# Regrouping the per-chunk ScalarE casts, VectorE remainders and modulation sums in the front phase of the layer kernel (`h_chunk`)

A Trainium2 kernel in Tile, reviewed for correctness before it was run.

## The reference

~~~python
import math
import jax, jax.numpy as jnp
from jax import lax
import numpy as np
D_MODEL = 1024
BATCH = 1
SEQ = 1024
DEPTH = 1
ML_H = 4
ML_HD = D_MODEL // 8
ML_W = ML_H * ML_HD
ML_CONV = 4
ML_CHUNK = 64
ATT_H = 8
ATT_KV = 2
ATT_HD = 64
ATT_W = ATT_H * ATT_HD
WINDOW = 128
ATT_BLOCK = WINDOW
ROPE_THETA = 10000.0
MIX_W = ML_W + ATT_W
IN_COLS = 4 * ML_W + 2 * ML_H + ATT_W + 2 * ATT_KV * ATT_HD
D_FF = 2816
FFN_CONV = 3
N_MOD = 6
RMS_EPS = 1e-6
kernel_name = "hybrid_mlstm_swa_convffn_layer"
def rms_norm(x, g):
    xf = x.astype(jnp.float32)
    y = xf * lax.rsqrt(jnp.mean(xf * xf, axis=-1, keepdims=True) + RMS_EPS)
    return (y * g.astype(jnp.float32)).astype(x.dtype)
def causal_dwconv(x, w, b):
    k_len, ch = w.shape
    y = lax.conv_general_dilated(
        x, w[:, None, :].astype(x.dtype), window_strides=(1,),
        padding=((k_len - 1, 0),), dimension_numbers=("NWC", "WIO", "NWC"),
        feature_group_count=ch)
    return y + b.astype(x.dtype)
def rope(x, pos):
    half = x.shape[-1] // 2
    inv = ROPE_THETA ** (-jnp.arange(half, dtype=jnp.float32) / half)
    ang = pos.astype(jnp.float32)[:, None] * inv[None, :]
    cos = jnp.cos(ang)[None, :, None, :]
    sin = jnp.sin(ang)[None, :, None, :]
    xf = x.astype(jnp.float32)
    x1, x2 = xf[..., :half], xf[..., half:]
    return jnp.concatenate([x1 * cos - x2 * sin, x2 * cos + x1 * sin], axis=-1)
def sliding_window_attention(q, k, v, sinks):
    B, S, H, D = q.shape
    G = k.shape[2]
    R = H // G
    nb = S // ATT_BLOCK
    qb = q.reshape(B, nb, ATT_BLOCK, G, R, D)
    kb = k.reshape(B, nb, ATT_BLOCK, G, D)
    vb = v.reshape(B, nb, ATT_BLOCK, G, D)
    pad = ((0, 0), (1, 0), (0, 0), (0, 0), (0, 0))
    kband = jnp.concatenate([jnp.pad(kb, pad)[:, :-1], kb], axis=2)
    vband = jnp.concatenate([jnp.pad(vb, pad)[:, :-1], vb], axis=2)
    s = jnp.einsum('bnqgrd,bnkgd->bngrqk', qb, kband) * (1.0 / math.sqrt(D))
    qi = jnp.arange(ATT_BLOCK)[:, None] + ATT_BLOCK
    kj = jnp.arange(2 * ATT_BLOCK)[None, :]
    rel = qi - kj
    band = (rel >= 0) & (rel < WINDOW)
    kpos = jnp.arange(nb)[:, None, None] * ATT_BLOCK + kj[None] - ATT_BLOCK
    valid = band[None] & (kpos >= 0)
    s = jnp.where(valid[None, :, None, None], s, -jnp.inf)
    sk = sinks.astype(jnp.float32).reshape(G, R)[None, None, :, :, None, None]
    m = jnp.maximum(jnp.max(s, axis=-1, keepdims=True), sk)
    p = jnp.exp(s - m)
    denom = jnp.sum(p, axis=-1, keepdims=True) + jnp.exp(sk - m)
    p = p / denom
    o = jnp.einsum('bngrqk,bnkgd->bnqgrd', p, vband)
    return o.reshape(B, S, H, D)
def mlstm_chunkwise(q, k, v, i_pre, logf):
    B, S, H, D = q.shape
    L = ML_CHUNK
    nc = S // L
    to_c = lambda t: t.reshape(B, nc, L, H, D).transpose(1, 0, 3, 2, 4)
    to_cg = lambda t: t.reshape(B, nc, L, H).transpose(1, 0, 3, 2)
    causal = jnp.tril(jnp.ones((L, L), dtype=bool))
    def step(carry, xs):
        C, n, m = carry
        qc, kc, vc, ic, fc = xs
        b = jnp.cumsum(fc, axis=-1)
        dmat = jnp.where(causal, b[..., :, None] - b[..., None, :] + ic[..., None, :], -jnp.inf)
        m_inter = b + m[..., None]
        m_t = jnp.maximum(m_inter, jnp.max(dmat, axis=-1))
        w_inter = jnp.exp(m_inter - m_t)
        sqk = jnp.einsum('bhtd,bhsd->bhts', qc, kc) * jnp.exp(dmat - m_t[..., None])
        num = jnp.einsum('bhts,bhsd->bhtd', sqk, vc) + \
            w_inter[..., None] * jnp.einsum('bhvk,bhtk->bhtv', C, qc)
        den = jnp.sum(sqk, axis=-1) + w_inter * jnp.einsum('bhk,bhtk->bht', n, qc)
        h = num / jnp.maximum(jnp.abs(den), jnp.exp(-m_t))[..., None]
        b_last = b[..., -1]
        g = b_last[..., None] - b + ic
        m_new = jnp.maximum(b_last + m, jnp.max(g, axis=-1))
        decay = jnp.exp(b_last + m - m_new)
        ws = jnp.exp(g - m_new[..., None])
        C_new = decay[..., None, None] * C + jnp.einsum('bhsv,bhsk->bhvk', vc * ws[..., None], kc)
        n_new = decay[..., None] * n + jnp.einsum('bhs,bhsk->bhk', ws, kc)
        return (C_new, n_new, m_new), h
    init = (jnp.zeros((B, H, D, D), jnp.float32), jnp.zeros((B, H, D), jnp.float32),
            jnp.zeros((B, H), jnp.float32))
    _, hs = lax.scan(step, init, (to_c(q), to_c(k), to_c(v), to_cg(i_pre), to_cg(logf)))
    return hs.transpose(1, 0, 3, 2, 4).reshape(B, S, H, D)
def token_mixer(h, w_in, ml_conv_w, ml_conv_b, ml_i_b, ml_f_b, ml_norm_g,
                attn_sinks, attn_norm_g, w_out):
    B, S, _ = h.shape
    proj = h @ w_in
    cuts = [2 * ML_W, 3 * ML_W, 4 * ML_W, 4 * ML_W + 2 * ML_H, 4 * ML_W + 2 * ML_H + ATT_W]
    qk_ml, v_ml, o_ml, gates, q_at, kv_at = jnp.split(proj, cuts, axis=-1)
    qk_ml = jax.nn.silu(causal_dwconv(qk_ml, ml_conv_w, ml_conv_b)).astype(jnp.float32)
    q_ml = qk_ml[..., :ML_W].reshape(B, S, ML_H, ML_HD)
    k_ml = qk_ml[..., ML_W:].reshape(B, S, ML_H, ML_HD) * (1.0 / math.sqrt(ML_HD))
    v_ml = v_ml.astype(jnp.float32).reshape(B, S, ML_H, ML_HD)
    gates = gates.astype(jnp.float32)
    i_pre = gates[..., :ML_H] + ml_i_b.astype(jnp.float32)
    logf = jax.nn.log_sigmoid(gates[..., ML_H:] + ml_f_b.astype(jnp.float32))
    h_ml = mlstm_chunkwise(q_ml, k_ml, v_ml, i_pre, logf)
    h_ml = rms_norm(h_ml, ml_norm_g)
    h_ml = h_ml * jax.nn.sigmoid(o_ml.astype(jnp.float32).reshape(B, S, ML_H, ML_HD))
    h_ml = h_ml.reshape(B, S, ML_W).astype(h.dtype)
    pos = jnp.arange(S)
    q_at = rope(q_at.reshape(B, S, ATT_H, ATT_HD), pos)
    k_at = rope(kv_at[..., :ATT_KV * ATT_HD].reshape(B, S, ATT_KV, ATT_HD), pos)
    v_at = kv_at[..., ATT_KV * ATT_HD:].astype(jnp.float32).reshape(B, S, ATT_KV, ATT_HD)
    o_at = sliding_window_attention(q_at, k_at, v_at, attn_sinks).reshape(B, S, ATT_W)
    o_at = rms_norm(o_at, attn_norm_g).astype(h.dtype)
    return jnp.concatenate([h_ml, o_at], axis=-1) @ w_out
def conv_ffn(h, w_up, conv_w, conv_b, w_down):
    u = causal_dwconv(h @ w_up, conv_w, conv_b)
    g, val = u[..., :D_FF], u[..., D_FF:]
    return (jax.nn.gelu(g, approximate=True) * val) @ w_down
def setup_inputs(seed: int = 0) -> dict:
    key = jax.random.key(seed)
    ks = jax.random.split(key, 24)
    f32 = jnp.float32
    nrm = lambda k, shp, s: jax.random.normal(k, shp, f32) * s
    gain = lambda k, shp: 1.0 + 0.05 * jax.random.normal(k, shp, f32)
    L = DEPTH
    f_bias = jnp.linspace(3.0, 6.0, ML_H, dtype=f32)[None, :] + nrm(ks[7], (L, ML_H), 0.1)
    return {
        "x": nrm(ks[0], (BATCH, SEQ, D_MODEL), 1.0),
        "c": nrm(ks[1], (BATCH, D_MODEL), 1.0),
        "w_ada": nrm(ks[2], (L, D_MODEL, N_MOD * D_MODEL), 0.5 * D_MODEL ** -0.5),
        "b_ada": nrm(ks[3], (L, N_MOD * D_MODEL), 0.02),
        "pre_mix_g": gain(ks[4], (L, D_MODEL)),
        "w_in": nrm(ks[5], (L, D_MODEL, IN_COLS), D_MODEL ** -0.5),
        "ml_conv_w": nrm(ks[6], (L, ML_CONV, 2 * ML_W), ML_CONV ** -0.5),
        "ml_conv_b": nrm(ks[8], (L, 2 * ML_W), 0.02),
        "ml_i_b": nrm(ks[9], (L, ML_H), 0.1),
        "ml_f_b": f_bias,
        "ml_norm_g": gain(ks[10], (L, ML_H, ML_HD)),
        "attn_sinks": nrm(ks[11], (L, ATT_H), 1.0),
        "attn_norm_g": gain(ks[12], (L, ATT_W)),
        "w_out": nrm(ks[13], (L, MIX_W, D_MODEL), MIX_W ** -0.5),
        "post_mix_g": gain(ks[14], (L, D_MODEL)),
        "pre_ffn_g": gain(ks[15], (L, D_MODEL)),
        "w_up": nrm(ks[16], (L, D_MODEL, 2 * D_FF), D_MODEL ** -0.5),
        "ffn_conv_w": nrm(ks[17], (L, FFN_CONV, 2 * D_FF), FFN_CONV ** -0.5),
        "ffn_conv_b": nrm(ks[18], (L, 2 * D_FF), 0.02),
        "w_down": nrm(ks[19], (L, D_FF, D_MODEL), D_FF ** -0.5),
        "post_ffn_g": gain(ks[20], (L, D_MODEL)),
    }
def reference(x, c, w_ada, b_ada, pre_mix_g, w_in, ml_conv_w, ml_conv_b, ml_i_b,
              ml_f_b, ml_norm_g, attn_sinks, attn_norm_g, w_out, post_mix_g,
              pre_ffn_g, w_up, ffn_conv_w, ffn_conv_b, w_down, post_ffn_g):
    c_act = jax.nn.silu(c)
    for l in range(DEPTH):
        mod = c_act @ w_ada[l] + b_ada[l]
        sh1, sc1, g1, sh2, sc2, g2 = [t[:, None, :] for t in jnp.split(mod, N_MOD, axis=-1)]
        h = rms_norm(x, pre_mix_g[l]) * (1.0 + sc1) + sh1
        y = token_mixer(h, w_in[l], ml_conv_w[l], ml_conv_b[l], ml_i_b[l], ml_f_b[l],
                        ml_norm_g[l], attn_sinks[l], attn_norm_g[l], w_out[l])
        x = x + g1 * rms_norm(y, post_mix_g[l])
        h = rms_norm(x, pre_ffn_g[l]) * (1.0 + sc2) + sh2
        y = conv_ffn(h, w_up[l], ffn_conv_w[l], ffn_conv_b[l], w_down[l])
        x = x + g2 * rms_norm(y, post_ffn_g[l])
    return x
_drawn_inputs = setup_inputs
def setup_inputs(seed=0):
    import zlib
    import numpy as np
    out = dict(_drawn_inputs(seed))
    spreads = {}
    factors = {'pre_mix_g': 3.941,
     'ml_conv_b': 64.0,
     'ml_i_b': 200.0,
     'ml_norm_g': 7.908,
     'attn_sinks': 22.9,
     'attn_norm_g': 4.366,
     'post_mix_g': 4.058,
     'pre_ffn_g': 2.942,
     'ffn_conv_b': 7.449,
     'post_ffn_g': 4.208}
    for name, (base, spread) in spreads.items():
        noise = np.random.default_rng([zlib.crc32(name.encode()), seed]).standard_normal(out[name].shape)
        drawn = base * np.exp(spread * noise) if base else spread * noise
        out[name] = __import__('jax').numpy.asarray(drawn.astype(out[name].dtype))
    for name, factor in factors.items():
        out[name] = (out[name] * factor).astype(out[name].dtype)
    return out
~~~

## The kernel before

This version passed the check below.

Parts that the change does not touch are left out, as marked.

~~~python
import math
from contextlib import ExitStack
import numpy as np
import concourse.bass as bass
import concourse.tile as tile
from concourse import mybir
from concourse._compat import with_exitstack
F32 = mybir.dt.float32
F32R = mybir.dt.float32r
AF = mybir.ActivationFunctionType
ALU = mybir.AluOpType
AX = mybir.AxisListType
PSUM = bass.MemoryType.PSUM
DRAM = bass.MemoryType.DRAM
P = 128
D = 1024
S = 1024
NB = S // P
KD = D // P
ML_H = 4
HD = 128
ATT_H = 8
DFF = 2816
NFF = DFF // P
EPS = 1e-6
NEG = -1e30
C_BADA = 0
C_PREMIX = C_BADA + 48
C_PREFFN = C_PREMIX + 8
C_POSTMIX = C_PREFFN + 8
C_POSTFFN = C_POSTMIX + 8
C_MIXG = C_POSTFFN + 8
C_MLCW = C_MIXG + 8
C_MLCB = C_MLCW + 32
C_FCW = C_MLCB + 8
C_FCB = C_FCW + 3 * 2 * NFF
NCOL = C_FCB + 2 * NFF
K_ID = 0
K_COS = K_ID + 128
K_SIN = K_COS + 256
NCONST = K_SIN + 256
VG = 264
VW = HD + 2
ATT0 = ML_H * VW
MIXC = ATT0 + 512
@with_exitstack
def layer_kernel(
# ... lines 48 to 61 left out
    out: bass.AP,
    dbg=None,
):
    nc = tc.nc
    V, A, G, T = nc.vector, nc.scalar, nc.gpsimd, nc.tensor
# ... lines 67 to 79 left out
    cp = ctx.enter_context(tc.tile_pool(name="const", bufs=1))
    drp = ctx.enter_context(tc.tile_pool(name="scratch", bufs=1, space=DRAM))
    ident = cp.tile([P, P], F32, name="ident")
    cv = cp.tile([P, NCOL], F32, name="cv")
    rw = cp.tile([P, 16], F32, name="rw")
    ones = cp.tile([P, P], F32, name="ones")
    neghalf = cp.tile([P, 8], F32, name="neghalf")
    mod = cp.tile([P, 48], F32, name="mod")
    gains = cp.tile([P, 4, 8], F32, name="gains")
    nsink = cp.tile([P, 8], F32, name="nsink")
    g_mix, g_ffn, p_mix, p_ffn = (gains[:, i, :] for i in range(4))
    g_dram = drp.tile([2, D], F32, name="g_dram")
    u_dram = drp.tile([2, 32, P], F32, name="u_dram")
    x1_dram = drp.tile([S, D], F32, name="x1_dram")
    hp = ctx.enter_context(tc.tile_pool(name="hT", bufs=1))
    mixp = ctx.enter_context(tc.tile_pool(name="mix", bufs=1))
    wp = ctx.enter_context(tc.tile_pool(name="w", bufs=1))
    px = ctx.enter_context(tc.tile_pool(name="psum_x", bufs=1, space=PSUM))
    adap = tc.alloc_tile_pool(name="ada", bufs=1, side="right")
    py = tc.alloc_tile_pool(name="psum_y", bufs=1, space=PSUM)
    mm = lambda name: px.tile([P, 512], F32, tag="mm", bufs=2, name=name)
    pB = lambda name: px.tile([P, 512], F32, tag="B", bufs=2, name=name)
    pA = lambda name: py.tile([P, 512], F32, tag="A", bufs=2, name=name)
    pC = lambda name: py.tile([P, 512], F32, tag="C", bufs=2, name=name)
    def block_tile(b, name):
        return mixp.tile([P, MIXC], F32, tag=f"mix{b}", name=name)
    def transposed_pair(i, name):
        return tuple(hp.tile([P, KD, 512], F32R, tag=f"{part}{i}", name=f"{name}{part}{i}") for part in ("hi", "lo"))
    def w_raw(name):
        return wp.tile([P, 4 * VG], F32, tag="raw", bufs=3, name=name)
    def w_pair(name):
        return tuple(wp.tile([P, 4 * VG], F32R, tag=part, bufs=3, name=f"{name}{part}") for part in ("hi", "lo"))
    rests = {}
    def w_unit(src, w, name, engs=(V,), dst=None):
        raw = w_raw(f"{name}raw")
        nc.sync.dma_start(raw[:, :w], src)
        hi, lo = (dst or w_pair)(name)
        n = w // len(engs)
        for i, eng in enumerate(engs):
            s = slice(i * n, (i + 1) * n)
            rests[name] = split(hi[:, s], lo[:, s], raw[:, s], eng)[1]
        return hi, lo
    cb = adap.tile([P, D], F32, name="cb")
    ubk = adap.tile([P, 4 + S], F32, name="ubk")
    yp = tc.alloc_tile_pool(name="first_qk", bufs=1, side="right")
    ap0 = tc.alloc_tile_pool(name="start", bufs=1, side="right")
    xT = ap0.tile([P, KD, S], F32, name="xT")
    ch8, th8 = (ap0.tile([KD, P], F32, name=n) for n in ("ch8", "th8"))
    eps = ap0.tile([P, 1], F32, name="eps")
    V.memset(ones, 1.0)
    V.memset(neghalf, -0.5)
    V.memset(eps, EPS)
    def ada_load(j, w):
        nc.sync.dma_start(w, w_ada[j * P : (j + 1) * P, :])
        return w
    def ada_sum(j, w):
        return V.scalar_tensor_tensor(w, w, 0.5, cb, op0=ALU.mult, op1=ALU.mult, accum_out=mod[:, j : j + 1])
    def behind(dma, mm_):
        tc.add_manual_dep(dma.ins, mm_.ins.name, mybir.DependencyInfo(mybir.DependencyClass.Sync, mybir.DependencyReason.DATA), reason="load in step")
    def order(later, earlier):
        tc.add_manual_dep(later.ins, earlier.ins.name, mybir.DependencyInfo(mybir.DependencyClass.NoSync, mybir.DependencyReason.DATA), reason="order")
    def mod_shift(part, k0, k1):
        s = slice(8 * part + k0, 8 * part + k1)
        V.tensor_tensor(mod[:, s], mod[:, s], cv[:, C_BADA + 8 * part + k0 : C_BADA + 8 * part + k1], op=ALU.add)
    def mod_gain(dst, part, base, k0, k1, plus):
        mod_shift(part, k0, k1)
        V.scalar_tensor_tensor(
            dst[:, k0:k1], mod[:, 8 * part + k0 : 8 * part + k1], plus,
            cv[:, base + k0 : base + k1], op0=ALU.add, op1=ALU.mult,
        )
    units = []
    NU = 22
    def ensure(n):
        while len(units) < min(n, NU):
            u = len(units)
            if u in (4, 5):
                units.append(w_unit(w_vg[u - 4], 4 * VG, f"w{u}"))
            else:
                units.append(w_unit(w_in[u if u < 4 else u - 2], 1024, f"w{u}"))
    front = tc.manual_schedule()
    front.__enter__()
    hT = [transposed_pair(i, "hT") for i in range(2)]
    ssq = cp.tile([P, NB], F32, name="ssq")
    rst = cp.tile([P, NB], F32, name="rst")
    gb = cp.tile([P, KD], F32, name="gb")
    sqs = [block_tile(i, f"sq{i}")[:, :D] for i in (0, 1, 3)]
    acc = block_tile(2, "acc")[:, :D]
    def x_load(k):
        nc.sync.dma_start(xT[:, k, :], xt[k * P : (k + 1) * P, :])
    def ada_tile(k, i, j):
        if k % 4 == 0:
            return ap0.tile([P, D], F32, tag=f"w{i}", name=f"ada{j}")
        return block_tile((4, 6, 0)[k % 4 - 1] + i, f"ada{j}")[:, :D]
    adas = {}
    def ada_pair(k, which=(0, 1)):
        for i in which:
            j = (8 + k, k)[i]
            adas[j] = ada_load(j, ada_tile(k, i, j))
    first = []
    def first_load(u, i):
        if len(first) <= u:
            raw = w_raw(f"w{u}raw")
            units.append(w_pair(f"w{u}"))
            first.append((raw, *units[u]))
        c = slice(512 * i, 512 * (i + 1))
        nc.sync.dma_start(first[u][0][:, c], w_in[u][:, c])
    def first_split(u, i):
        raw, hi, lo = (t[:, 512 * i : 512 * (i + 1)] for t in first[u])
        return lambda: A.copy(hi, raw), lambda: V.tensor_tensor(lo, raw, f(hi), op=ALU.subtract)
    nc.scalar.dma_start(ch8, c.rearrange("o (k m) -> (o k) m", k=KD))
    x_load(0)
    nc.sync.dma_start(ident, consts[:, K_ID : K_ID + P])
    for k in range(1, KD):
        x_load(k)
    ada_pair(0, (0,))
    nc.sync.dma_start(cv, cols)
    ada_pair(0, (1,))
    first_load(0, 0)
    ada_pair(1, (0,))
    first_load(1, 0)
    ada_pair(1, (1,))
    first_load(0, 1)
    first_load(1, 1)
    ada_pair(2)
    nc.sync.dma_start(rw, rows.to_broadcast([P, 16]))
    def shift_gain(k):
        c = slice(k, k + 1)
        V.tensor_tensor(mod[:, c], mod[:, c], cv[:, C_BADA + k : C_BADA + k + 1], op=ALU.add)
        V.scalar_tensor_tensor(g_mix[:, c], mod[:, 8 + k : 9 + k], cv[:, C_PREMIX + k : C_PREMIX + k + 1], gb[:, c], op0=ALU.mult, op1=ALU.add)
    halves_ = [slice(512 * t, 512 * (t + 1)) for t in range(2)]
    def h_scale(k, ts, r):
        V.scalar_tensor_tensor(xT[:, k, ts], xT[:, k, ts], g_mix[:, k : k + 1], r, op0=ALU.mult, op1=ALU.mult)
    def h_part(k, t):
        hk = xT[:, k, halves_[t]]
        hi, lo = (part[:, k, :] for part in hT[t])
        sh = mod[:, k : k + 1]
        return (
            lambda: A.activation(hi, hk, AF.Identity, bias=sh),
            lambda: V.scalar_tensor_tensor(lo, hk, sh, f(hi), op0=ALU.add, op1=ALU.subtract),
        )
    def x_square(k, ts):
        A.activation((acc if k == 0 else sqs[k % 3])[:, ts], xT[:, k, ts], AF.Square)
    def x_add(k, ts):
        V.tensor_tensor(acc[:, ts], acc[:, ts], sqs[k % 3][:, ts], op=ALU.add)
    whole = slice(0, S)
    warm = pC("warm")
    x_square(0, whole)
    A.activation(th8, ch8, AF.Tanh, scale=0.5)
    V.scalar_tensor_tensor(ch8, th8, 1.0, ch8, op0=ALU.add, op1=ALU.mult)
    cbs = []
    for h in range(2):
        cbs.append((mm, pB)[h](f"cb{h}"))
        for i in range(4):
            k = 4 * h + i
            T.matmul(cbs[h][:, i * P : (i + 1) * P], ident[:KD, k : k + 1].to_broadcast([KD, P]), ch8, start=True, stop=True)
    for i in range(13):
        T.matmul(warm[:, :P], ones, ones, start=True, stop=True)
    x_square(1, whole)
    x_add(1, whole)
    for k in range(2, KD - 1):
        x_square(k, whole)
        x_add(k, whole)
        if k in (3, 4):
            h = k - 3
            A.copy(cb[:, 512 * h : 512 * (h + 1)], cbs[h])
    k = KD - 1
    for t in range(2):
        x_square(k, halves_[t])
    for t in range(2):
        x_add(k, halves_[t])
        pss = pA(f"ss{t}")
        bs = slice(4 * t, 4 * t + 4)
        for b in range(4 * t, 4 * t + 4):
            T.matmul(pss[:, b : b + 1], acc[:, b * P : (b + 1) * P], ones[:, 0:1], start=True, stop=True)
        A.activation(rst[:, bs], pss[:, bs], AF.Identity, bias=eps, scale=1.0 / D)
        G.tensor_tensor(rst[:, bs], rst[:, bs], neghalf[:, bs], op=ALU.pow)
    ada_pair(3)
    rbc = block_tile(3, "rbc")[:, :D]
    rbs = [p("rb") for p in (mm, pB)]
    for b in range(NB):
        T.matmul(rbs[b // 4][:, b % 4 * P : (b % 4 + 1) * P], rst[:, b : b + 1].to_broadcast([P, P]), ident, start=True, stop=True)
    for i in range(5):
        T.matmul(warm[:, :P], ones, ones, start=True, stop=True)
    V.scalar_tensor_tensor(gb, cv[:, C_BADA + 8 : C_BADA + 16], 1.0, cv[:, C_PREMIX : C_PREMIX + 8], op0=ALU.add, op1=ALU.mult)
    def ada_sums(k):
        for j in (8 + k, k):
            ada_sum(j, adas[j])
            yield
        shift_gain(k)
    for _ in ada_sums(0):
        pass
    second_sums = ada_sums(1)
    next(second_sums)
    w0, w1 = first_split(0, 0), first_split(1, 0)
    w0[0]()
    h0, h1 = h_part(0, 0), h_part(0, 1)
    h_scale(0, halves_[0], rbs[0])
    h0[0]()
    w0[1]()
    h0[1]()
    A.copy(rbc[:, :512], rbs[0])
    w1[0]()
    w1[1]()
    h_scale(0, halves_[1], rbs[1])
    h1[0]()
    h1[1]()
    A.copy(rbc[:, 512:], rbs[1])
    for _ in second_sums:
        pass
    def h_chunk(k):
        if k and k + 3 < KD:
            ada_pair(k + 3)
        sums = ada_sums(k + 2) if k + 2 < KD else iter(())
        if k + 1 < KD:
            h_scale(k + 1, whole, rbc)
            for t in range(2):
                cast, rest = h_part(k + 1, t)
                cast()
                next(sums, None)
                rest()
        next(sums, None)
        if k == 0:
            for u in range(2):
                for do in first_split(u, 1):
                    do()
        ensure({1: 3, 3: 4}.get(k, 0))
    ada_left = list(range(16, 48))
    def ada_bg(pool, after=None):
        j = ada_left.pop(0)
        did = ada_sum(j, ada_load(j, pool.tile([P, D], F32, tag="w", bufs=2, name=f"ada{j}")))
        if after is not None:
            order(did, after)
    ends = {}
    def token_group(u, n, evac):
        (h0, l0), (h1, l1) = units[u], units[u + 1]
        uh = [h0[:, : 4 * n].rearrange("p (k n) -> p k n", k=4), h1[:, : 4 * n].rearrange("p (k n) -> p k n", k=4)]
        ul = [l0[:, : 4 * n].rearrange("p (k n) -> p k n", k=4), l1[:, : 4 * n].rearrange("p (k n) -> p k n", k=4)]
        pairs = [(b, h) for p in (0, NB - 2) for h in range(2) for b in (p, p + 1)]
        todo = pairs[:4] + [(b, h) for b in range(2, NB - 2) for h in range(2)] + pairs[4:]
        tiles = {}
        for b, h in todo:
            hi, lo = hT[b // 4]
            ts = slice((b % 4) * P, (b % 4 + 1) * P)
            if b not in tiles:
                tiles[b] = mm(f"tg{u}_{b}")
            ps = tiles[b]
            for k in range(4 * h, 4 * h + 4):
                ends[u, b] = mm3(ps[:, :n], hi[:, k, ts], lo[:, k, ts], uh[h][:, k % 4, :], ul[h][:, k % 4, :], k == 0, k == KD - 1)
            if h:
                evac(b, ps)
    pkv = [p(f"kv{i}") for i in range(2) for p in (pA, pC)]
    pv = [p(f"v{i}") for i in range(2) for p in (mm, pB)]
    def passes(k):
        if k == 0:
            return [(n, b) for t in range(2) for n in range(2) for b in range(4 * t, 4 * t + 4)]
        return [(n, b) for n in ((0, 1) if k < KD - 1 else (1, 0)) for b in range(NB)]
    for k in range(KD):
        h_chunk(k)
        for n, b in passes(k):
                hi, lo = hT[b // 4]
                ts = slice((b % 4) * P, (b % 4 + 1) * P)
                uh, ul = (part[:, (k % 4) * 256 : (k % 4 + 1) * 256] for part in units[2 * (k // 4) + n])
                ps = (pkv, pv)[n][b // 2][:, 256 * (b % 2) : 256 * (b % 2 + 1)]
                mm3(ps, hi[:, k, ts], lo[:, k, ts], uh, ul, k == 0 and b % 2 == 0, k == KD - 1 and b % 2 == 1)
    V.tensor_scalar(nsink, rw[:, 8:16], -1.0, None, op0=ALU.mult)
    front.__exit__(None, None, None)
    ap0.release()
    mix = [block_tile(b, f"mix{b}") for b in range(NB)]
    vscale = 0.25 / math.sqrt(HD)
    def mix_v(b):
        return mix[b][:, :ATT0].rearrange("p (h v) -> p h v", h=ML_H)
    def mix_chunk(b, k):
        return mix_v(b)[:, k, :HD] if k < ML_H else mix[b][:, ATT0 + (k - ML_H) * P : ATT0 + (k - ML_H + 1) * P]
    ap_ = tc.alloc_tile_pool(name="att", bufs=1, side="right")
    khi = ap_.tile([P, S], F32R, name="khi")
    klo = ap_.tile([P, S], F32R, name="klo")
    vat = ap_.tile([P, NB, 2, 65], F32, name="vat")
    G.memset(vat[:, :, :, 64:65], 1.0)
    trig = ap_.tile([P, 2, NB, 32], F32, name="trig")
    nc.scalar.dma_start(trig.rearrange("p t b f -> p (t b f)"), consts[:, K_COS:])
    cos, sin = trig[:, 0], trig[:, 1]
    gates = cp.tile([P, 64], F32, name="gates")
    def rope(dst, src, b, nh):
        cb_ = cos[:, b, :].unsqueeze(1).unsqueeze(1).to_broadcast([P, nh, 2, 32])
        sb_ = sin[:, b, :].unsqueeze(1).to_broadcast([P, nh, 32])
        ta = ap_.tile([P, 256], F32, tag="ra", bufs=2, name=f"ra{b}_{nh}")
        tb = ap_.tile([P, 256], F32, tag="rb", bufs=2, name=f"rb{b}_{nh}")
        ta = ta[:, : nh * 64].rearrange("p (h t f) -> p h t f", h=nh, t=2)
        tb = tb[:, : nh * 64].rearrange("p (h t f) -> p h t f", h=nh, t=2)
        V.tensor_tensor(ta, src, cb_, op=ALU.mult)
        V.tensor_tensor(tb[:, :, 0, :], src[:, :, 1, :], sb_, op=ALU.mult)
        V.tensor_tensor(tb[:, :, 1, :], src[:, :, 0, :], sb_, op=ALU.mult)
        G.tensor_tensor(dst[:, :, 0, :], ta[:, :, 0, :], tb[:, :, 0, :], op=ALU.subtract)
        G.tensor_tensor(dst[:, :, 1, :], ta[:, :, 1, :], tb[:, :, 1, :], op=ALU.add)
    krs = {}
    def k_turn(b):
        ps = pkv[b // 2][:, 256 * (b % 2) : 256 * (b % 2 + 1)]
        kr = krs[b] = ap_.tile([P, 256], F32, tag="qr", bufs=2, name=f"kr{b}")
        rope(kr[:, :P].rearrange("p (h t f) -> p h t f", h=2, t=2),
             ps[:, :P].rearrange("p (h t f) -> p h t f", h=2, t=2), b, 2)
        A.copy(vat[:, b, :, :64], ps[:, P : 2 * P].rearrange("p (v d) -> p v d", v=2))
    def k_split(b):
        pk = pB(f"pk{b}")
        T.transpose(pk[:, :P], krs[b][:, :P], ident)
        ts = slice(b * P, (b + 1) * P)
        split(khi[:, ts], klo[:, ts], pk[:, :P])
    later = ap_.tile([P, P], F32, name="later")
    G.memset(later, 1.0)
    G.affine_select(later, later, pattern=[[1, P]], compare_op=ALU.is_ge, fill=0.0, base=-1, channel_multiplier=-1)
    rsta = cp.tile([P, NB], F32, name="rsta")
    marks = []
    def att_front(gi, b, ps):
        qr = ap_.tile([P, 256], F32, tag="qr", bufs=2, name=f"qr{gi}_{b}")
        rope(qr.rearrange("p (h t f) -> p h t f", h=4, t=2),
             ps[:, :256].rearrange("p (h t f) -> p h t f", h=4, t=2), b, 4)
        pq = pB(f"pq{gi}_{b}")
        for i in range(2):
            T.transpose(pq[:, i * P : (i + 1) * P], qr[:, i * P : (i + 1) * P], ident)
        qhi = ap_.tile([P, 256], F32R, tag="qhi", bufs=2, name=f"qhi{gi}_{b}")
        qlo = ap_.tile([P, 256], F32R, tag="qlo", bufs=2, name=f"qlo{gi}_{b}")
        A.activation(qhi, pq[:, :256], AF.Copy, scale=0.125)
        marks.append(V.scalar_tensor_tensor(qlo, pq[:, :256], 0.125, f(qhi), op0=ALU.mult, op1=ALU.subtract))
        ngm = ap_.tile([P, 4], F32, tag="ngm", bufs=3, name=f"ngm{gi}_{b}")
        mx = ap_.tile([P, 4], F32, tag="mx", bufs=3, name=f"mx{gi}_{b}")
        es = ap_.tile([P, 4], F32, tag="es", bufs=4, name=f"es{gi}_{b}")
        sinks = rw[:, 8:16].rearrange("p (v j) -> p j v", v=2)[:, 2 * gi : 2 * gi + 2, :]
        nsk = nsink.rearrange("p (v j) -> p j v", v=2)[:, 2 * gi : 2 * gi + 2, :]
        sm = ap_.tile([P, 4, P], F32, tag="sm", bufs=4, name=f"sm{gi}_{b}")
        kn = P if b == 0 else 2 * P
        ks = slice((b + 1) * P - kn, (b + 1) * P)
        pss = [pA(f"s{gi}_{b}_{v}")[:, : 2 * kn].rearrange("p (j k) -> p j k", j=2) for v in range(2)]
        for i in range(2):
            for n, (qt, kt) in enumerate(((qhi, khi), (qhi, klo), (qlo, khi))):
                for v in range(2):
                    r = slice(64 * v, 64 * v + 64)
                    T.matmul(pss[v][:, i, :], qt[r, i * P : (i + 1) * P], kt[r, ks], start=n == 0, stop=n == 2)
        smv = sm.rearrange("p (j v) k -> p v j k", v=2)
        for v in range(2):
            si = smv[:, v]
            if b == 0:
                A.copy(si, pss[v])
                G.affine_select(si, si, pattern=[[0, 2], [-1, P]], compare_op=ALU.is_ge, fill=NEG, base=0, channel_multiplier=1)
            else:
                A.copy(si, pss[v][:, :, P:])
                V.copy_predicated(si, bc(later.bitcast(mybir.dt.uint32), 1, [P, 2, P]), pss[v][:, :, :P])
        V.tensor_reduce(mx, sm, axis=AX.X, op=ALU.max)
        V.scalar_tensor_tensor(ngm.rearrange("p (j v) -> p j v", v=2), mx.rearrange("p (j v) -> p j v", v=2), -1.0, nsk, op0=ALU.mult, op1=ALU.min)
        for i in range(4):
            A.activation(sm[:, i, :], sm[:, i, :], AF.Exp, bias=ngm[:, i : i + 1])
        V.tensor_tensor(es.rearrange("p (j v) -> p j v", v=2), ngm.rearrange("p (j v) -> p j v", v=2), sinks, op=ALU.add)
        A.activation(es, es, AF.Exp)
        return sm, es
    def att_back(gi, b, sm, den):
        pt = pB(f"pt{gi}_{b}").rearrange("p (a b) -> p a b", a=4)
        for i in range(4):
            T.transpose(pt[:, i, :], sm[:, i, :], ident)
        pT = ap_.tile([P, 4, P], F32, tag="pT", bufs=4, name=f"pT{gi}_{b}")
        A.copy(pT, pt)
        pTs = [(pT, vat[:, max(b - 1, 0)])]
        if b:
            pN = ap_.tile([P, 4, P], F32, tag="pT", bufs=4, name=f"pN{gi}_{b}")
            G.affine_select(pN, pT, pattern=[[0, 4], [1, P]], compare_op=ALU.is_ge, fill=0.0, base=0, channel_multiplier=-1)
            G.affine_select(pT, pT, pattern=[[0, 4], [-1, P]], compare_op=ALU.is_ge, fill=0.0, base=-1, channel_multiplier=1)
            pTs.insert(0, (pN, vat[:, b]))
        po = pC(f"po{gi}_{b}")[:, :260].rearrange("p (j v d) -> p j v d", j=2, v=2)
        for i in range(4):
            for n, (pt_, va) in enumerate(pTs):
                T.matmul(po[:, i // 2, i % 2, :], pt_[:, i, :], va[:, i % 2, :], start=n == 0, stop=n == len(pTs) - 1)
        V.tensor_tensor(den.rearrange("p (j v) -> p j v", v=2), den.rearrange("p (j v) -> p j v", v=2), po[:, :, :, 64], op=ALU.add)
        V.reciprocal(den, den)
        V.tensor_tensor(
            mix[b][:, ATT0:].rearrange("p (v g j d) -> p g v j d", v=2, g=2, j=2)[:, gi],
            po.rearrange("p j v d -> p v j d")[:, :, :, :64],
            bc(den.rearrange("p (j v) -> p v j", v=2), 3, [P, 2, 2, 64]),
            op=ALU.mult,
        )
        if gi == 1:
            sq = ap_.tile([P, 4, P], F32, tag="sm", bufs=4, name=f"asq{b}")
            A.activation(sq.rearrange("p a b -> p (a b)"), mix[b][:, ATT0:], AF.Square, accum_out=ssq[:, b : b + 1])
            rstd_of(rsta[:, b : b + 1], ssq[:, b : b + 1], 512)
            G.tensor_scalar(mix[b][:, ATT0:], mix[b][:, ATT0:], rsta[:, b : b + 1], 0.0, op0=ALU.mult, op1=ALU.add)
    def v_evac(b, p, ps):
        A.activation(mix_v(b)[:, 2 * p : 2 * p + 2, :HD], ps.rearrange("p (h v) -> p h v", h=2), AF.Copy, scale=vscale)
    second = tc.manual_schedule(engines={mybir.EngineType.DVE})
    second.__enter__()
    ensure(6)
    for b in range(NB):
        v_evac(b, 1, pv[b // 2][:, 256 * (b % 2) : 256 * (b % 2 + 1)])
    def v_gates(b, ps):
        v_evac(b, 0, ps[:, :256])
        A.copy(gates.rearrange("p (g b) -> p g b", g=8)[:, :, b], ps[:, 256:264])
        if b + 2 < NB:
            k_turn(b + 2)
        k_split(b)
        if b == 6:
            ensure(8)
        ada_bg(ap_)
        if b == 3:
            ensure(7)
    for b in range(NB):
        G.memset(mix_v(b)[:, :, HD : HD + 1], vscale)
    k_turn(0)
    k_turn(1)
    token_group(4, VG, v_gates)
    V.tensor_tensor(gates.rearrange("p (g b) -> p g b", g=8), gates.rearrange("p (g b) -> p g b", g=8), bc(rw[:, 0:8], 2, [P, 8, NB]), op=ALU.add)
    ensure(8)
    second.__exit__(None, None, None)
    rows_ = []
    def att_group(u, gi):
# ... lines 489 to 503 left out
    gcol = cp.tile([P, 4, 32], F32, name="gcol")
    gt_ = yp.tile([P, D], F32, tag="yk", name="gate_rows")
    R = 32
# ... lines 507 to 513 left out
    A.activation(tA, tA, AF.Exp)
    V.tensor_scalar(tB, tA, 2.0, None, op0=ALU.add)
    V.reciprocal(tB, tB)
    V.tensor_tensor(tA, tA, tB, op=ALU.mult)
    V.tensor_tensor(tB, tA, tA, op=ALU.mult)
    V.tensor_scalar(tC, tB, 1.0 / 17.0, None, op0=ALU.mult)
    for n in (15, 13, 11, 9, 7, 5, 3):
        V.scalar_tensor_tensor(tC, tC, 1.0 / n, tB, op0=ALU.add, op1=ALU.mult)
    V.scalar_tensor_tensor(tC, tC, 1.0, tA, op0=ALU.add, op1=ALU.mult)
    V.tensor_scalar(tA, gf_, 0.0, None, op0=ALU.min)
    V.scalar_tensor_tensor(tC, tC, -2.0, tA, op0=ALU.mult, op1=ALU.add)
    def gates_rows():
# ... lines 526 to 568 left out
    def gates_columns(arow, frow, wrow, t1, t2, t3, mprev):
        pg2 = pC("pg2")
        for i, r in enumerate((arow, frow, wrow)):
            turned = T.transpose(pg2[:, 32 * i : 32 * i + 32], r, ident[:R, :R])
            if i == 0:
                order(turned, ends[8, 7])
        V.tensor_scalar(t2, ident[:R, :R], t1[:, 0:1], None, op0=ALU.mult)
        T.matmul(pg2[:, 96:128], ones[:R, :], t2, start=True, stop=True)
        V.tensor_copy(gcol, pg2[:, 0:128].rearrange("p (a b) -> p a b", a=4))
# ... lines 578 to 582 left out
    lp = tc.alloc_tile_pool(name="ml", bufs=1, side="right")
    def conv_chunk(u, ch, name):
# ... lines 585 to 588 left out
        if kind == "q":
            ub = wp.tile([P, 4 + S], F32, tag="ub", bufs=1, name=f"ub{name}")
        else:
            ub = ubk if h % 2 == 0 else lp.tile([P, 4 + S], F32, tag="ubk", name=f"ub{name}")
# ... lines 593 to 598 left out
        y = (yp, lp)[h % 2].tile([P, S], F32, tag=f"y{kind}", name=f"y{name}")
# ... lines 600 to 607 left out
    def ml_head(h, q, k):
        ub = lp.tile([P, 2, NB, P], F32, tag="U", bufs=2, name=f"U{h}")
# ... lines 610 to 614 left out
        sums = lp.tile([P, 8], F32, tag="sums", bufs=2, name=f"sums{h}")
        tmp = lp.tile([P, 8], F32, tag="mtmp", bufs=2, name=f"mtmp{h}")
        Cst = None
        for g in range(2):
            cs = slice(8 * h + 4 * g, 8 * h + 4 * g + 4)
            us, es = (ub[:, i, 4 * g : 4 * g + 4, :] for i in range(2))
            dm = lp.tile([P, 4, P], F32, tag="dm", bufs=2, name=f"dm{h}_{g}")
# ... lines 622 to 624 left out
            qw = lp.tile([P, 4, P], F32, tag="qw", bufs=2, name=f"qw{h}_{g}")
# ... lines 626 to 632 left out
            sq = lp.tile([P, 4, P], F32, tag="sq", bufs=2, name=f"sq{h}_{g}")
            V.tensor_tensor(sq, pS.rearrange("p (a b) -> p a b", a=4), dm, op=ALU.mult)
            kw = lp.tile([P, 4, P], F32, tag="kw", bufs=2, name=f"kw{h}_{g}")
            V.tensor_tensor(kw, pK.rearrange("p (a b) -> p a b", a=4), bc(ws_c[:, cs], 2, [P, 4, P]), op=ALU.mult)
            for i in range(4):
# ... lines 638 to 643 left out
                if b < NB - 1:
                    st = pB(f"st{h}_{b}")
                    T.matmul(st[:, : HD + 1], kw[:, i, :], v, start=True, stop=True)
                    Cn = lp.tile([P, 130], F32, tag="C", bufs=3, name=f"C{h}_{b}")
# ... lines 648 to 655 left out
                jk = lp.tile([P, P], F32, tag="jk", bufs=1, name=f"jk{h}_{b}")
                A.activation(jk, tot[:, :HD], AF.Square, accum_out=sums[:, b : b + 1])
            gs = slice(4 * g, 4 * g + 4)
            tm, sm = tmp[:, gs], sums[:, gs]
            V.tensor_tensor(tm, tm, fl_c[:, cs], op=ALU.max)
            V.reciprocal(tm, tm)
# ... lines 662 to 687 left out
    op = tc.alloc_tile_pool(name="wout", bufs=1, side="right")
# ... lines 689 to 694 left out
    prow = op.tile([8, 2, P], F32, name="prow")
# ... lines 696 to 700 left out
    def row_broadcast(i, name, after=None):
        t = wp.tile([P, 4 + S], F32, tag="ub", name=name)[:, :D]
        dma = nc.sync.dma_start(t, g_dram[i : i + 1, :].to_broadcast([P, D]))
        if after is not None:
            behind(dma, after)
        return t
# ... lines 707 to 711 left out
    for k in range(KD):
        raw = w_raw(f"woraw{k}")
        nc.sync.dma_start(raw[:, :D], w_out[k * P : (k + 1) * P, :])
        wo.append([op.tile([P, D], F32R, name=f"wo{part}{k}") for part in ("hi", "lo")])
        split(*wo[k], raw[:, :D], G if k % 2 == 0 else V)
    o_group(u + 2, 1)
    py = tc.alloc_tile_pool(name="psum_z", bufs=1, space=PSUM)
    pU = lambda name: py.tile([P, D], F32, tag="u", bufs=2, name=name)
    halves = [slice(512 * h, 512 * (h + 1)) for h in range(2)]
    ssb = cp.tile([P, 2, NB], F32, name="ssb")
    rsb = cp.tile([P, 2, NB], F32, name="rsb")
    def pair_tile(pool, tag, name):
        return pool.tile([P, 2, 4, 512], F32R, tag=tag, name=name)
    A11, A12 = pair_tile(hp, "hi0", "A11"), pair_tile(hp, "lo0", "A12")
    F = [hp.tile([P, KD, 512], F32, tag=tag, name=f"F{i}") for i, tag in enumerate(("hi1", "lo1"))]
# ... lines 727 to 739 left out
    EARLY = 4
# ... lines 741 to 745 left out
    def w_slot(n, name):
# ... lines 747 to 750 left out
        else:
            i = (n - 2 * EARLY - 5) % 7
            if i in (1, 3, 5, 6):
                if "l" not in wslots:
                    wslots["l"] = hp.tile([P, 4, 2, 512], F32R, tag="lo1", name="wl")
                return wslots["l"][:, (1, 3, 5, 6).index(i)]
            tag = "hi"
        return wp.tile([P, 4 * VG], F32R, tag=tag, bufs=3, name=name)[:, :D].rearrange("p (a b) -> p a b", a=2)
# ... lines 759 to 763 left out
    def up_tees(j):
        if j not in tees:
            g, v = up_raw(j, 0), up_raw(j, 1)
            t12, t34 = (mixp.tile([P, MIXC], F32, tag=f"mix{3 + i}", name=f"T{j}_{i}") for i in range(2))
# ... lines 768 to 790 left out
    def half_tiles(tag, name):
        t = mixp.tile([P, MIXC], F32, tag=tag, name=name)
        return t[:, :512], t[:, 512:D]
    PAIR = (("mix1", "mix2"), ("mix5", "mix6"), ("mix3", "mix4"), ("mix1", "mix2"))
# ... lines 795 to 803 left out
    def rstd(dst, ssq):
        V.tensor_scalar(dst, ssq, 1.0 / D, EPS, op0=ALU.mult, op1=ALU.add)
        G.tensor_tensor(dst, dst, neghalf[:, :1], op=ALU.pow)
    sums = []
    mts = [mix_t(0)]
    for b in range(NB):
# ... lines 810 to 831 left out
        t = block_tile(m, f"tn{b}")[:, :D]
        V.tensor_scalar(t, xb, rsb[:, 1, b : b + 1], None, op0=ALU.mult)
        ts = slice((b % 4) * P, (b % 4 + 1) * P)
        for h in range(2):
# ... lines 836 to 849 left out
        if 4 <= b < 7:
            sums.append(pair_sums(b - 4))
    op.release()
    py.release()
    pd = tc.alloc_tile_pool(name="psum_d", bufs=1, space=PSUM)
    pD = lambda name: pd.tile([P, 512], F32, tag="d", bufs=4, name=name)
    sp = tc.alloc_tile_pool(name="sums", bufs=1, side="right")
    S1, S2, S3, S4 = (pair_tile(sp, f"S{i}", f"S{i}") for i in (1, 2, 3, 4))
    def pair_split(b):
        ts = slice(b * P, (b + 1) * P)
        for s, dst in zip(sums[b], (S1, S2, S3, S4)):
            cast, rest = split(dst[:, 0, :, ts], dst[:, 1, :, ts], s)
            if b == 0:
                order(cast, splits[2 * EARLY - 1][0])
                order(rest, splits[2 * EARLY - 1][1])
    left = {1: A11, 2: A12, 3: S4, 5: S1, 6: S2, 7: S3}
    hist = []
# ... lines 867 to 882 left out
    NP = 11
    a_dram = drp.tile([7, NP, P, 512], F32, name="a_dram")
    PLANE = {1: 0, 7: 1, 2: 2, 4: 3, 5: 4, 6: 5, 3: 6}
    aT = {}
    def ff_tile(tag, name):
        pool, kw = (wp, dict(bufs=1)) if tag == "ub" else (wp, dict(bufs=3)) if tag == "lo" else (mixp, {})
        n = {"ub": 4 + S, "lo": 4 * VG}.get(tag, MIXC)
        return pool.tile([P, n], F32, tag=tag, name=name, **kw)[:, :D]
# ... lines 891 to 946 left out
    for b in range(3):
        pair_split(b)
    sums.append(pair_sums(3))
    pair_split(3)
    left[4] = pair_tile(hp, "hi1", "A22")
# ... lines 952 to 956 left out
    dp = tc.alloc_tile_pool(name="down", bufs=1, side="right")
    STREAM = AHEAD = 5
    rb = {}
    HOME = {5: "hi0", 6: "hi0", 7: "lo0", 8: "lo0", 0: "hi1", 1: "hi1"}
    def resident(r):
        if r not in rb:
            if r in HOME:
                mates = [q for q in HOME if HOME[q] == HOME[r]]
                t = hp.tile([P, 2, 4, 512], F32, tag=HOME[r], name=f"rb{r}")
                rb.update({q: t[:, n] for n, q in enumerate(mates)})
            else:
                rb[r] = dp.tile([P, 4, 512], F32, name=f"rb{r}")
# ... lines 969 to 974 left out
    def d_slot(name):
# ... lines 976 to 979 left out
        return wp.tile([P, 4 * VG], F32R, tag=("hi", "lo")[i % 2], bufs=3, name=name)[:, :D].rearrange("p (a b) -> p a b", a=2)
# ... lines 981 to 1044 left out
    X = d_banks("dx")
# ... lines 1046 to 1049 left out
    Z = d_banks("dz")
    d_product(Z, 2, True)
    y0 = [dp.tile([P, D], F32, name=f"y0_{tb}") for tb in range(4)]
    c22 = [dp.tile([P, 512], F32, name=f"c22_{tb}") for tb in range(4)]
    for tb in range(4):
        V.tensor_tensor(y0[tb][:, :512], sn[tb], Z[tb], op=ALU.add)
    Y = Z
# ... lines 1057 to 1066 left out
    for tb in range(4):
        V.tensor_tensor(c22[tb], s5[tb], X[tb], op=ALU.add)
        A.activation(s5[tb], c22[tb], AF.Square, accum_out=ssb[:, 1, 4 + tb : 5 + tb])
        V.tensor_scalar(ssb[:, 1, 4 + tb : 5 + tb], ssb[:, 1, 4 + tb : 5 + tb], D * EPS, None, op0=ALU.add)
        V.tensor_tensor(c22[tb], c22[tb], g2b[:, 512:], op=ALU.mult)
        x1s.append(ff_tile(f"mix{4 + tb}", f"x1_{tb}"))
        behind(nc.sync.dma_start(x1s[tb], x1_dram[tb * P : (tb + 1) * P, :]), hist[-1])
    d_product(Y, 3, False)
    for tb in range(4):
        V.tensor_tensor(y0[tb][:, 512:], sn[tb], Y[tb], op=ALU.add)
    in_order.__exit__(None, None, None)
    TAIL = 4
    d_product(X, 4, False, NP - TAIL)
# ... lines 1080 to 1111 left out
def _constants():
# ... lines 1113 to 1115 left out
    inv = (10000.0 ** (-np.arange(half) / half)).astype(np.float32)
    ang = np.arange(S, dtype=np.float32)[:, None] * inv[None, :]
    for base, fn in ((K_COS, np.cos), (K_SIN, np.sin)):
        t = fn(ang.astype(np.float64)).astype(np.float32).reshape(NB, P, half)
# ... lines 1120 to 1123 left out
def _layout(inputs):
# ... lines 1125 to 1132 left out
    pair = [half_units(np.concatenate([ka, va], axis=1)), half_units(vm[:, 256:])]
    parts = [w[i : i + 1] for i in range(2) for w in pair]
    parts += [half_units(qa[:, :256]), half_units(qa[:, 256:])]
    for h in range(ML_H):
        parts.append(chunk_unit(qk[:, 128 * h : 128 * h + 128]))
        parts.append(chunk_unit(qk[:, 512 + 128 * h : 512 + 128 * h + 128]))
    for p in range(2):
        parts.append(half_units(om[:, 256 * p : 256 * p + 256]))
    w_up = g["w_up"][0].reshape(KD, P, 2, NFF, P).transpose(3, 2, 1, 0, 4).reshape(2 * NFF, P, D)
    cv = np.concatenate(
# ... lines 1143 to 1156 left out
    )
    rows = np.concatenate([g["ml_i_b"][0], g["ml_f_b"][0], g["attn_sinks"][0]])[None, :]
    return {
        "x": g["x"].reshape(S, D),
# ... lines 1161 to 1163 left out
        "w_vg": w_vg,
        "w_in": np.concatenate(parts, axis=0),
        "w_out": g["w_out"][0],
        "w_up": w_up,
# ... lines 1168 to 1172 left out
def kernel(**inputs):
# ... lines 1174 to 1177 left out
    for name, a in _layout(inputs).items():
        a = np.ascontiguousarray(a)
        arrays[f"in_{name}_dram"] = a
        args.append(nc.dram_tensor(f"in_{name}_dram", a.shape, mybir.dt.from_np(a.dtype), kind="ExternalInput").ap())
    args.append(nc.dram_tensor("out_dram", (S, D), F32, kind="ExternalOutput").ap())
# ... lines 1183 to 1187 left out
~~~

## The change

The front phase turns each 128-row chunk of the normalised input into a rounded `hi` part, made on ScalarE, and a `lo` remainder, made on VectorE, while the adaLN dot products for a later chunk run in between. The change issues both halves' casts first, then a modulation sum, then both remainders. ScalarE can then run its two casts back to back, and VectorE does useful summing before it needs the cast results.

~~~diff
--- before.py
+++ after.py
@@ -291,12 +291,13 @@
             ada_pair(k + 3)
         sums = ada_sums(k + 2) if k + 2 < KD else iter(())
         if k + 1 < KD:
             h_scale(k + 1, whole, rbc)
-            for t in range(2):
-                cast, rest = h_part(k + 1, t)
+            parts = [h_part(k + 1, t) for t in range(2)]
+            for cast, _ in parts:
                 cast()
-                next(sums, None)
+            next(sums, None)
+            for _, rest in parts:
                 rest()
         next(sums, None)
         if k == 0:
             for u in range(2):
~~~

## The check

The check is the build for the chip, then a run in the instruction-level simulator with its race detector on. The run must end, and the outputs must be finite and agree with the reference within bounds. The ways it can end:

A. it passes
B. a data race: two accesses to the same memory (SBUF, PSUM or DRAM) that nothing orders, a PSUM bank conflict among them
C. a semaphore race: a wait that different increments can meet, or an increment or clear that is not ordered with a wait and can change what the wait sees
D. deadlock or hang: instructions wait on each other for ever, whether the build finds the cycle, the simulator stops, or the run times out
E. NaN or inf turns up in an output or on the way
F. wrong values: finite, but they differ from the reference by more than the check allows
G. a read of memory that was never written or still holds another tile's data, or an access out of bounds
H. the build refuses the kernel: no space, an operand or instruction that the hardware rules do not allow, or a check of the builder such as low-precision accumulation
I. the chip stops the program with an error

## The review, before the run

**Generator steps against `next` calls.** This is the riskiest part, because `sums` is a generator and its work happens only when it is stepped. `ada_sums(k)` does `ada_sum(8 + k)`, yields, does `ada_sum(k)`, yields, and only after the second yield reaches `shift_gain(k)`. Running all of it takes three steps.

- Before the change, `h_chunk` stepped it twice inside `for t in range(2)` and once more at the function-level `next(sums, None)`. That is three steps, the last of which ran `shift_gain` and ended the generator.
- After the change there is one `next(sums, None)` between the casts and the remainders, plus the function-level one. That is two steps. The generator is left suspended at its second yield and then dropped.

**Which columns lose their writer.**
- Column 0 is safe: `for _ in ada_sums(0): pass` exhausts its generator.
- Column 1 is safe: `next(second_sums)` followed by `for _ in second_sums` exhausts it.
- Columns 2 to 7 come only from `ada_sums(k + 2)` in `h_chunk` trips 0 to 5. Each gets both sums and no `shift_gain`.

`shift_gain` is the only visible writer of `g_mix[:, c]`. `g_mix` is `gains[:, 0, :]`, and no memset or other initialisation of `gains` is shown. `mod_gain` takes its destination as an argument and could write other gains later, but not ahead of this use.

**First bad use.** `h_chunk(0)` runs `h_scale(1, whole, rbc)` with a valid gain. `h_chunk(1)` runs `h_scale(2, whole, rbc)`, whose scalar operand is `g_mix[:, 2:3]`. Those 4 bytes per partition have never been written.

The `const` pool has `bufs=1`, and `gains` already received its slot from the writes of columns 0 and 1. No earlier tile is shown owning the bytes, so the stale-tile refusal should not be what fires. The simulator supplies NaN, and the multiply makes all of `xT[:, 2, :]` NaN. The casts and remainders then put NaN into `hT`, and `mm3` spreads it through all of `pkv` and `pv`.

**A second loss in the same place.** `shift_gain` also adds `cv[:, C_BADA + k]` to `mod[:, k]`, which is `sh` in `h_part`. Columns 2 to 7 therefore also lack the `b_ada` shift. That alone would be a finite wrong value, but the NaN comes first.

**Checked and found safe.**
- Closures: `h_part` binds `hk`, `hi`, `lo` and `sh` per call, so holding two pairs in `parts` does not mix the halves.
- Cast before remainder: each `rest` reads `f(hi)` of its own half, and both casts precede both remainders. Tile tracks the ScalarE to VectorE dependency.
- Engine order: casts need `h_scale`, remainders need casts, and the sum in between needs only its load and `cb`. There is no cycle.
- `ada` tile reuse: pairs 4 to 7 reuse the storage of pairs 0 to 3. Both `ada_sum` reads of each pair are still issued before the reuse, so no slot waits for ever.
- `mod` accumulator columns: both `accum_out` columns are still written for every chunk.
- Last trips: for `k = 6` and `k = 7`, `sums` is `iter(())`, so the missing step does nothing there.
- PSUM: `passes`, the `mm3` start and stop flags and the bank assignment are unchanged.
- `ensure({1: 3, 3: 4}...)` and `first_split` keep their places.

**Least trusted place.** It is the pair of `next(sums, None)` calls, two where the generator needs three. The doubt left is the name of the failure. The root is a never-written read (G), but the simulator fills such memory with NaN instead of refusing the read, so a non-finite value at `h_scale(2)` is the likelier report.

Chances: A 0.01, B 0.01, C 0.005, D 0.01, E 0.54, F 0.02, G 0.38, H 0.02, I 0.005.

Forecast: E

## The result

The version read memory that it had not written, or went out of bounds.

~~~text
RuntimeError: Attempt to read data for sbuf tensor gains_66 (id: 12) accessed memory that's uninitialized
~~~

## The repair

A later version passed the same check. Against the failing version:

~~~diff
--- before.py
+++ after.py
@@ -292,19 +292,20 @@
         sums = ada_sums(k + 2) if k + 2 < KD else iter(())
         if k + 1 < KD:
             h_scale(k + 1, whole, rbc)
             parts = [h_part(k + 1, t) for t in range(2)]
             for cast, _ in parts:
                 cast()
             next(sums, None)
             for _, rest in parts:
                 rest()
-        next(sums, None)
+        for _ in sums:
+            pass
         if k == 0:
             for u in range(2):
                 for do in first_split(u, 1):
                     do()
         ensure({1: 3, 3: 4}.get(k, 0))
     ada_left = list(range(16, 48))
     def ada_bg(pool, after=None):
         j = ada_left.pop(0)
         did = ada_sum(j, ada_load(j, pool.tile([P, D], F32, tag="w", bufs=2, name=f"ada{j}")))
~~~

## Why

**The fault.** `ada_sums` is a generator whose last action lies past its second `yield`:

- Step 1 runs `ada_sum` for `j = 8 + k` and yields.
- Step 2 runs `ada_sum` for `j = k` and yields.
- Step 3 leaves the loop, runs `shift_gain(k)` and ends.

All three steps are needed. The old `h_chunk` made them with two `next(sums, None)` calls inside `for t in range(2)` and one after it. The change moved the casts and remainders into two separate loops and left a single `next(sums, None)` between them. With the one further down, that makes two steps. The generator stops at its second `yield` and is discarded, so `shift_gain` never runs. Python raises nothing, because an unfinished generator is legal.

**What goes unwritten.** `shift_gain(k)` writes `g_mix[:, c]`, where `g_mix` is `gains[:, 0, :]`, and adds `cv[:, C_BADA + k : C_BADA + k + 1]` into `mod[:, c]`. Column 0 is covered by `for _ in ada_sums(0):`. Column 1 is covered by `next(second_sums)` and the later `for _ in second_sums:`. Columns 2 to 7 depend on `ada_sums(k + 2)` in trips `k = 0` to `5` of `h_chunk`, and each of those falls one step short.

**How the message comes about.** In code order:

- `h_chunk(0)` calls `h_scale(1, whole, rbc)`, which reads column 1, and that column is written. It then makes two steps of `ada_sums(2)`.
- `h_chunk(1)` calls `h_scale(2, whole, rbc)`. Its scalar operand is `g_mix[:, 2:3]`, which nothing before it has written.

The simulator stopped with `Attempt to read data for sbuf tensor gains_66 (id: 12) accessed memory that's uninitialized`. The tensor name matches the `gains` tile. Columns 0 and 1 were written, so the tile itself was allocated and partly filled; only part of it was missing.

**The repair.** The one line that matters replaces the second `next(sums, None)` with `for _ in sums:` and `pass`. In trips 0 to 5 the remaining `next` makes step 1, and the loop makes steps 2 and 3. `shift_gain` therefore runs in every such trip, one trip before its column is read. In trips 6 and 7 `sums` is `iter(())` and the loop is empty.

This cures the fault and does not merely silence the check: it restores both the gain and the `b_ada` shift. A memset of `gains` would have quieted the message and left both wrong (not run). The regrouped casts and remainders stay in the passing version unchanged, so they were not the cause.

**What is not settled.** The message names neither the column nor the instruction. Column 2 in `h_chunk(1)` follows from code order. The missing shift was never observed, because the run stopped first.

## On a chip

By the code it would do harm: six of the eight columns of `g_mix` would be whatever bytes SBUF held, and the matching columns of `mod` would lack their bias, so `hT` would be wrong, most likely with no error raised. Nothing shown says what unwritten SBUF holds on a chip, and this version was not run on one.

## The review in hindsight

The review found the cause: it counted three steps needed against two made, named columns 2 to 7, and placed the first bad read at `h_scale(2, whole, rbc)`. Counting the generator's steps against the `next` calls decided it.

It then chose E where the result was G. The step that went wrong is "the simulator fills such memory with NaN instead of refusing the read". The fill was taken to make it likelier that the read itself would go unreported, and the review gives no ground for that. The refusal for bytes of an earlier tile was rightly set aside; a report for bytes that were never written was left as the smaller chance, G at 0.38.

Its own chain already put the read before any product: the unwritten operand is fetched first, and the NaN in `xT[:, 2, :]` could only follow. A check at the read, where there is one, therefore comes first, and the cause it had already called "a never-written read (G)" was the better letter.

## What to carry to other kernels

When a loop that steps a generator is regrouped, count the `next` calls that run against the yields that run (here one `yield` statement, run twice) plus one, because code after the last `yield` needs one further step. A `next(sums, None)` that falls short leaves no trace in Python; draining with a `for` loop at the end makes the tail run whatever the count, but the drain must still come before the first reader of what the tail writes. For every column that the dropped tail would have written, find its first reader: in this run the simulator refused that read itself, before any NaN could reach an output.
